# A change to a kernel

A Trainium2 kernel in Tile for eight cores. Each change is traced through the code before it is run; then its result is given, and at the end why.

## The inputs

From the reference program:

~~~python
D_MODEL = 1024
BATCH = 1
SEQ = 2048
DEPTH = 1
DEC_BATCH = 1
DEC_SEQ = 1024
PAST_LEN = 128
CONV_WIDTH = 512
CONV_KERNEL = 31
N_HEADS = 4
HEAD_DIM = 64
V_DIM = 2 * HEAD_DIM
ATTN_WIDTH = N_HEADS * V_DIM
QK_WIDTH = N_HEADS * 2 * HEAD_DIM
ROPE_THETA = 10000.0
Q_BLOCK = 128
ALPHA = (2.0 * DEPTH) ** 0.25
BETA = (8.0 * DEPTH) ** -0.25
LN_EPS = 1e-5
SPLIT_SIZES = (CONV_WIDTH, CONV_WIDTH, CONV_WIDTH,
               QK_WIDTH, QK_WIDTH, ATTN_WIDTH,
               ATTN_WIDTH,
               D_MODEL, D_MODEL)
IN_WIDTH = sum(SPLIT_SIZES)
SPLIT_POINTS = tuple(int(v) for v in np.cumsum(SPLIT_SIZES)[:-1])
kernel_name = "hybrid_conformer_diffattn_encoder"
_first_inputs = setup_float32
_narrow_inputs = setup_float32
~~~

The reference program's inputs, by name, type and shape, before any split over the cores:

~~~text
x_prompt: bfloat16 [1, 2048, 1024]
x_sample: bfloat16 [1, 1024, 1024]
w_in: bfloat16 [1, 1024, 5632]
b_in: bfloat16 [1, 5632]
conv_dw: bfloat16 [1, 31, 512]
conv_dw_b: bfloat16 [1, 512]
conv_ln_g: bfloat16 [1, 512]
conv_ln_b: bfloat16 [1, 512]
w_conv_proj: bfloat16 [1, 512, 1024]
b_conv_proj: bfloat16 [1, 1024]
lam_q1: bfloat16 [1, 64]
lam_k1: bfloat16 [1, 64]
lam_q2: bfloat16 [1, 64]
lam_k2: bfloat16 [1, 64]
subln_g: bfloat16 [1, 128]
w_attn_o: bfloat16 [1, 512, 1024]
w_out: bfloat16 [1, 1024, 1024]
b_out: bfloat16 [1, 1024]
ln_g: bfloat16 [1, 1024]
ln_b: bfloat16 [1, 1024]
~~~

## The kernel

This version passes the check below. Parts that the changes do not touch are left out, as marked.

~~~python
import math
import ml_dtypes
import numpy as np
import concourse.bass as bass
from concourse import mybir
from concourse.libnrt import PhysicalAddress, get_dma_mask_from_physical
from concourse.libnrt_rust import logical_to_physical_core_id
BF = mybir.dt.bfloat16
F32 = mybir.dt.float32
I32 = mybir.dt.int32
AF = mybir.ActivationFunctionType
ALU = mybir.AluOpType
X = mybir.AxisListType.X
NC = 8
SEQ, DSEQ, D = 2048, 1024, 1024
SP, SS = SEQ // NC, DSEQ // NC
T = SP + SS
HALO = 15
TH = T + 4 * HALO
TAPS = 31
CW = SP + 2 * HALO + SS + 2 * HALO
CN = CW - 2 * HALO
ALPHA = 2.0 ** 0.25
LAM_INIT = 0.2
EPS = 1e-5
OSC = 2.0 ** -20
OCLAMP = 3.0e19 * OSC
SSQ_MAX = 3.4028234663852886e38 * OSC * OSC
GROUPS = [list(range(8))]
C_GA, C_GB, C_CG, C_Q, C_K, C_V, C_AG, C_MC, C_MA = 0, 512, 1024, 1536, 2048, 2560, 3072, 3584, 4608
B_DWB, B_LNG, B_LNB, B_CP, B_SUB = 44, 48, 52, 56, 64
KS = 4 * SS
V1 = 4 * 129
VS = V1 + 4
ARMS = 512
SAFE = 64.0 * 60.0 * 60.0
def input_shard_spec():
    return {}
def _tables():
    bf = ml_dtypes.bfloat16
    inv = 1.0 / np.power(10000.0, np.arange(0, 64, 2, dtype=np.float32) / 64.0)
    inv128 = np.tile(inv, 4)
    tab = np.zeros((NC, 128, 2 * T + 64), dtype=np.float32)
    for r in range(NC):
        pos = np.concatenate([r * SP + np.arange(SP), r * SS + np.arange(SS)]).astype(np.float32)
        ang = inv128[:, None] * pos[None, :]
        tab[r, :, 0:T] = np.cos(ang)
        tab[r, :, T:2 * T] = np.sin(ang)
# ... lines 49 to 67 left out
def kernel(tc, ins, outs):
# ... lines 69 to 72 left out
    pid = nc.sync.partition_id()
    w_in = ins["w_in"][0]
    import contextlib
    with contextlib.ExitStack() as st:
        st.enter_context(tc.manual_schedule())
        def sbp(name, bufs=1):
            return st.enter_context(tc.sbuf_pool(name=name, bufs=bufs))
        cp = sbp("cp")
        wp = sbp("wp", 4)
        ep = sbp("ep", 4)
        tp = sbp("tp", 2)
# ... lines 84 to 88 left out
        def gt(dt=F32, n=512):
            k = mode[1][mode[0] % len(mode[1])]
            mode[0] += 1
            if k == "o":
                return pso.tile([128, n], dt, name="o")
            if k == "s":
                w = pss.tile([128, 2 * n], dt, name="s")
                return w[:, 0:n]
            return pg.tile([128, n], dt, name="g")
        xp, xs = ins["x_prompt"][0], ins["x_sample"][0]
        cst = cp.tile([128, 4, 128], BF, name="cst")
        nc.scalar.dma_start(out=cst[:], in_=cst_d[:])
        ident, perm, bones, omean = cst[:, 0, :], cst[:, 1, :], cst[:, 2, :], cst[:, 3, :]
        def wload(c0, q=None, parts=1):
            t = wp.tile([128, 8, 512], BF, name="w")
            src = w_in[:, c0:c0 + 512].rearrange("(a p) f -> p a f", p=128)
            n = 512 // parts
            for i in range(parts):
                (q or nc.sync).dma_start(out=t[:, :, i * n:(i + 1) * n], in_=src[:, :, i * n:(i + 1) * n])
            return t
        w_gb = wp.tile([128, 8, 512], BF, name="w")
        gsrc = w_in[:, C_GB:C_GB + 512].rearrange("(a p) f -> p a f", p=128)
        xn = cp.tile([128, 3, D], BF, name="xn")
        xh = ep.tile([128, D], BF, name="e")
# ... lines 113 to 122 left out
        brow = cp.tile([128, 128], BF, name="brow")
        nc.vector.memset(brow[:], 0.0)
        def rowload(r0, ap, n):
            nc.gpsimd.dma_start(out=brow[r0:r0 + n, :], in_=ap.rearrange("(n p) -> n p", p=128))
# ... lines 127 to 132 left out
        cdw = cp.tile([TAPS, 512], BF, name="cdw")
        nc.gpsimd.dma_start(out=cdw[:], in_=ins["conv_dw"][0])
        w_ga = wload(C_GA)
        tab = cp.tile([128, 2 * T + 64], BF, name="tab")
# ... lines 137 to 140 left out
        bcst = cp.tile([128, 512 + 3 * D], BF, name="bcst")
        nc.sync.dma_start(out=bcst[:, 0:512], in_=ins["b_in"][0, C_V:C_V + 512].partition_broadcast(128))
        lamv = cp.tile([128, 4, 64], BF, name="lamv")
        for i, n in enumerate(("lam_q1", "lam_k1", "lam_q2", "lam_k2")):
            nc.sync.dma_start(out=lamv[:, i, :], in_=ins[n][0].partition_broadcast(128))
        xT = cp.tile([128, 8, TH], BF, name="xT")
# ... lines 147 to 155 left out
        bT = cp.tile([128, 128], F32, name="bT")
# ... lines 157 to 159 left out
        bTh = cp.tile([128, 128], F32, name="bTh")
        nc.vector.tensor_scalar(bTh[:], in0=bT[:], scalar1=0.5, scalar2=None, op0=ALU.mult)
        cw = cp.tile([128, 4, 32], F32, name="cw")
# ... lines 163 to 166 left out
        agsc = cp.tile([128, 1], F32, name="agsc")
        nc.vector.tensor_scalar(agsc[:], in0=bT[:, B_SUB:B_SUB + 1], scalar1=0.5 * (1.0 - LAM_INIT), scalar2=None, op0=ALU.mult)
        agb = cp.tile([128, 4], F32, name="agb")
        nc.vector.tensor_scalar(agb[:], in0=bT[:, C_AG // 128:C_AG // 128 + 4], scalar1=agsc[:], scalar2=None, op0=ALU.mult)
        cgb = cp.tile([128, 4], F32, name="cgb")
        nc.vector.tensor_scalar(cgb[:], in0=bT[:, C_CG // 128:C_CG // 128 + 4], scalar1=0.25, scalar2=None, op0=ALU.mult)
        mhalf = cp.tile([128, 1], F32, name="mhalf")
        nc.gpsimd.memset(mhalf[:], -0.5)
        def lam_setup():
            lp = sp_.tile([128, 2, 64], F32, name="lp", bufs=1)
            nc.vector.tensor_tensor(lp[:, 0, :], lamv[:, 0, :], lamv[:, 1, :], op=ALU.mult)
            nc.vector.tensor_tensor(lp[:, 1, :], lamv[:, 2, :], lamv[:, 3, :], op=ALU.mult)
            ls = sp_.tile([128, 2], F32, name="ls")
            nc.vector.tensor_reduce(ls[:], in_=lp[:], axis=X, op=ALU.add)
            le = sp_.tile([128, 2], F32, name="le")
            nc.scalar.activation(out=le[:], in_=ls[:], func=AF.Exp)
            nlam = cp.tile([128, 2], F32, name="nlam")
# ... lines 184 to 187 left out
        def proj(wt, j, n):
            ps = gt()
            for k in range(8):
                nc.tensor.matmul(ps[:, 0:n], lhsT=wt[:, k, j * 128:(j + 1) * 128], rhs=xT[:, k, 0:n], start=k == 0, stop=k == 7)
            return ps
        def bcol(c0, j):
            return c0 // 128 + j
        u = cp.tile([128, 4, CW], BF, name="u")
        uh = cp.tile([128, 4, 60], BF, name="uh")
        def glu(a):
            ps = proj(w_gb, a, TH)
            tb = tp.tile([128, 512], F32, name="tb")
            i = bcol(C_GB, a)
            nc.scalar.activation(out=tb[:, 0:TH], in_=ps[:, 0:TH], func=AF.Tanh, scale=0.5, bias=bTh[:, i:i + 1])
            ps = proj(w_ga, a, TH)
            av = tp.tile([128, 512], F32, name="av")
            i = bcol(C_GA, a)
            nc.scalar.activation(out=av[:, 0:TH], in_=ps[:, 0:TH], func=AF.Identity, scale=0.5, bias=bTh[:, i:i + 1])
            nc.vector.scalar_tensor_tensor(u[:, a, 15:15 + SP], in0=tb[:, 0:SP], scalar=1.0, in1=av[:, 0:SP], op0=ALU.add, op1=ALU.mult)
            nc.vector.scalar_tensor_tensor(u[:, a, 301:301 + SS], in0=tb[:, SP:T], scalar=1.0, in1=av[:, SP:T], op0=ALU.add, op1=ALU.mult)
            nc.vector.scalar_tensor_tensor(uh[:, a, :], in0=tb[:, T:TH], scalar=1.0, in1=av[:, T:TH], op0=ALU.add, op1=ALU.mult)
            for j, o in enumerate((0, 15 + SP, 30 + SP, 45 + SP + SS)):
                nc.gpsimd.tensor_tensor(u[:, a, o:o + 15], uh[:, a, j * 15:j * 15 + 15], msk[:, j * 15:j * 15 + 15], op=ALU.mult)
        accs = [tp.tile([128, CN], F32, name=f"acc{a}", bufs=1) for a in range(4)]
        def taps(eng, a):
            acc = accs[a]
            for j in range(TAPS):
                if j == 0:
                    eng.tensor_scalar(acc[:], in0=u[:, a, 0:CN], scalar1=cw[:, a, 0:1], scalar2=bT[:, B_DWB + a:B_DWB + a + 1], op0=ALU.mult, op1=ALU.add)
                else:
                    eng.scalar_tensor_tensor(acc[:], in0=u[:, a, j:j + CN], scalar=cw[:, a, j:j + 1], in1=acc[:], op0=ALU.mult, op1=ALU.add)
                yield
        def taps_pool(a):
            acc = accs[a]
            prs = {}
            def prod(j):
                if j < TAPS:
                    prs[j] = tp.tile([128, CN], F32, name="pr", bufs=3)
                    nc.scalar.activation(out=prs[j][:], in_=u[:, a, j:j + CN], func=AF.Copy, scale=cw[:, a, j:j + 1])
            nc.scalar.activation(out=acc[:], in_=u[:, a, 0:CN], func=AF.Identity, scale=cw[:, a, 0:1], bias=bT[:, B_DWB + a:B_DWB + a + 1])
            prod(1)
            yield
            for j in range(1, TAPS):
                prod(j + 1)
                nc.gpsimd.tensor_tensor(acc[:], acc[:], prs.pop(j)[:], op=ALU.add)
                yield
        vq, pq = [], []
        def run(q, n):
            while n and q:
                g = q.pop(0)
                try:
                    next(g)
                    q.append(g)
                    n -= 1
                except StopIteration:
                    pass
        def vec(n):
            run(vq, n)
        def pvec(n):
            run(pq, n)
        payk = cp.tile([128, 4 * SP], BF, name="payk")
        payv = cp.tile([128, 2 * V1], BF, name="payv")
        pays = cp.tile([128, KS + VS], BF, name="pays")
        qT = cp.tile([128, 4, T], BF, name="qT")
        qst = cp.tile([128, 4], F32, name="qst")
        kP = cp.tile([128, NC, 4 * SP], BF, name="kP")
        vP = cp.tile([128, NC, 2 * V1], BF, name="vP")
        kvS = cp.tile([128, NC, KS + VS], BF, name="kvS")
        pv3 = payv[:].rearrange("p (t h e) -> p t h e", t=2, h=4)
        ps3 = pays[:, KS:KS + V1].rearrange("p (h e) -> p h e", h=4)
        nc.gpsimd.memset(pv3[:, :, :, 128:129], 1.0)
        nc.gpsimd.memset(ps3[:, :, 128:129], 1.0)
        def rope(wt, c0, h, dst, stat):
            ps = proj(wt, h, T)
            kb = tp.tile([128, CN], BF, name="kb")
            i = bcol(c0, h)
            nc.scalar.activation(out=kb[:, 0:T], in_=ps[:, 0:T], func=AF.Identity, bias=bT[:, i:i + 1])
            t1 = tp.tile([128, CN], BF, name="t1")
            nc.vector.tensor_tensor(t1[:, 0:T], kb[:, 0:T], cosT, op=ALU.mult)
            yield
            ps2 = gt()
            nc.tensor.matmul(ps2[:, 0:T], lhsT=perm, rhs=kb[:, 0:T], start=True, stop=True)
            t2 = tp.tile([128, CN], BF, name="t2")
            nc.vector.tensor_tensor(t2[:, 0:T], ps2[:, 0:T], sinT, op=ALU.mult)
# ... lines 272 to 274 left out
            sq = tp.tile([128, CN], BF, name="sq")
# ... lines 276 to 278 left out
            ps4 = gt()
            nc.tensor.matmul(ps4[:, 0:T], lhsT=bones, rhs=sq[:, 0:T], start=True, stop=True)
            nc.vector.tensor_reduce(stat, in_=ps4[:, 0:T], axis=X, op=ALU.max)
            yield
        def vproj(t):
            ps = gt()
            for k in range(8):
                nc.tensor.matmul(ps[:], lhsT=xT[:, k, t * 128:(t + 1) * 128], rhs=w_v[:, k, :], start=k == 0, stop=k == 7)
            dst = pv3[:, t, :, 0:128] if t < 2 else ps3[:, :, 0:128]
            nc.vector.tensor_tensor(dst, ps[:].rearrange("p (h e) -> p h e", h=4), bcst[:, 0:512].rearrange("p (h e) -> p h e", h=4), op=ALU.add)
        kst = cp.tile([128, 4], F32, name="kst")
        for a in range(4):
            glu(a)
            if a == 0:
                pq.append(taps_pool(0))
            else:
                vq.append(taps(nc.vector, a))
                vec(4 if a < 3 else 1)
                pvec(3)
        w_q = wload(C_Q)
        w_cg = wload(C_CG)
        kr = []
        for h in range(4):
            kr.append(rope(w_k, C_K, h, [(payk[:, h * SP:(h + 1) * SP], 0, SP), (pays[:, h * SS:(h + 1) * SS], SP, SS)], kst[:, h:h + 1]))
            next(kr[h])
            if h >= 1:
                next(kr[h - 1])
            vec(1)
            pvec(1)
        w_ag = wload(C_AG)
        with tc.collective(replica_groups=GROUPS, shared_outs=[kP[:], vP[:], kvS[:]], sems=3) as cc:
            incs = []
            def bcast(n, o, i):
                incs.append(cc.remote_dma_broadcast_einops(o[:], i[:], remote_sem=cc.sems[n], repeat="R p f -> S p R f"))
            vproj(0)
            next(kr[3])
            vec(2)
            next(kr[0])
            next(kr[1])
            bcast(0, kP, payk)
            vproj(1)
            vec(2)
            bcast(1, vP, payv)
            next(kr[0])
            next(kr[1])
            next(kr[2])
            next(kr[3])
            vproj(2)
            vec(1)
            next(kr[2])
            next(kr[3])
            nc.vector.tensor_scalar(pays[:, KS + V1:KS + V1 + 4], in0=kst[:], scalar1=1.02, scalar2=None, op0=ALU.mult)
            bcast(2, kvS, pays)
            for n, o in enumerate((kP, vP, kvS)):
                cc.wait_inc(cc.sems[n], incs[n], acquire=[o[:]])
        wms = [wload(C_MC)]
        for i, n in enumerate(("b_out", "ln_g", "ln_b")):
            nc.sync.dma_start(out=bcst[:, 512 + i * D:512 + (i + 1) * D], in_=ins[n][0].partition_broadcast(128))
        b_out, ln_g, ln_b = (bcst[:, 512 + i * D:512 + (i + 1) * D] for i in range(3))
        qr = []
        for h in range(4):
            qr.append(rope(w_q, C_Q, h, [(qT[:, h, :], 0, T)], qst[:, h:h + 1]))
            next(qr[h])
            if h >= 1:
                next(qr[h - 1])
            vec(1)
            pvec(1)
        wms.append(wload(C_MC + 512))
        nlam = lam_setup()
        cg = cp.tile([128, 4, T], BF, name="cg")
        ag = cp.tile([128, 4, T], BF, name="ag")
        def gate(wt, c0, j, dst, hscale, hbias):
            ps = proj(wt, j, T)
            t = tp.tile([128, 512], F32, name="tb")
            i = bcol(c0, j)
            nc.scalar.activation(out=t[:, 0:T], in_=ps[:, 0:T], func=AF.Tanh, scale=0.5, bias=bTh[:, i:i + 1])
            hh = tp.tile([128, 512], F32, name="av")
            nc.scalar.activation(out=hh[:, 0:T], in_=ps[:, 0:T], func=AF.Identity, scale=hscale, bias=hbias)
            nc.vector.scalar_tensor_tensor(dst, in0=t[:, 0:T], scalar=1.0, in1=hh[:, 0:T], op0=ALU.add, op1=ALU.mult)
        sig = cp.tile([128, 16, T], BF, name="sig")
        oc = cp.tile([128, 3, 4, 128], F32, name="oc")
        ss = cp.tile([128, 3, 4], F32, name="ss")
        slow = cp.tile([128, 3, 4, 128], BF, name="slow")
        nc.gpsimd.memset(slow[:], 0.0)
        flagf = cp.tile([128, 1], F32, name="flagf")
        esc = cp.tile([128, 1], F32, name="esc")
        flagt = cp.tile([1, 1], I32, name="flagt")
        oT = cp.tile([128, 4, T], BF, name="oT")
        ones = cp.tile([1, 128], BF, name="ones")
        nc.gpsimd.memset(ones[:], 1.0)
        kP4 = kP[:].rearrange("p r (h t) -> p r h t", h=4)
        kS4 = kvS[:, :, 0:KS].rearrange("p r (h t) -> p r h t", h=4)
        vP5 = vP[:].rearrange("p r (t h e) -> p r t h e", t=2, h=4)
        vS5 = kvS[:, :, KS:KS + V1].rearrange("p r (t h e) -> p r t h e", t=1, h=4)
        kmb = sp_.tile([128, 1], BF, name="kmb")
        def flag1():
            km = sp_.tile([128, 4], F32, name="km")
            nc.vector.tensor_reduce(km[:], in_=kvS[:, :, KS + V1:KS + V1 + 4].rearrange("p r h -> p h r"), axis=X, op=ALU.max)
            nc.vector.tensor_tensor(km[:], km[:], qst[:], op=ALU.mult)
            km1 = sp_.tile([128, 1], F32, name="km1")
            nc.vector.tensor_reduce(km1[:], in_=km[:], axis=X, op=ALU.max)
            nc.vector.tensor_scalar(kmb[:], in0=km1[:], scalar1=1.02, scalar2=None, op0=ALU.mult)
        def flag2():
            psf = gt(BF, 1024)
            nc.tensor.transpose(psf[0:1, 0:128], kmb[:], ident)
            kmx = sp_.tile([1, 1], BF, name="kmx")
            nc.vector.tensor_reduce(kmx[:], in_=psf[0:1, 0:128], axis=X, op=ALU.max)
            nc.vector.tensor_scalar(flagt[:], in0=kmx[:], scalar1=SAFE, scalar2=None, op0=ALU.is_lt)
            psb = gt()
            nc.tensor.matmul(psb[:, 0:1], lhsT=ones[:], rhs=kmx[:], start=True, stop=True)
            nc.vector.tensor_scalar(flagf[:], in0=psb[:, 0:1], scalar1=SAFE, scalar2=None, op0=ALU.is_lt)
            nc.vector.tensor_scalar(esc[:], in0=flagf[:], scalar1=0.125, scalar2=None, op0=ALU.mult)
        def geom(prompt):
            nq = SP if prompt else SS
            k4, v5 = (kP4, vP5) if prompt else (kS4, vS5)
            return nq, 0 if prompt else SP, k4, v5, nq // 128, 512 // nq
        def evac(o, eng):
            oe = tp.tile([128, 258], F32, name="oe")
            (nc.scalar.copy if eng else nc.vector.tensor_copy)(oe[:], o[:, 0:258])
            return oe
        def normalize(oe, t, h):
            o2 = oe[:].rearrange("p (c e) -> p c e", c=2)
            r = sp_.tile([128, 2], F32, name="r")
            nc.vector.reciprocal(r[:].rearrange("p (c o) -> p c o", o=1), o2[:, :, 128:129])
            nc.vector.tensor_tensor(r[:], r[:], nlam[:], op=ALU.mult)
            tmp = sp_.tile([128, 128], F32, name="otmp", bufs=2)
            nc.vector.tensor_scalar(tmp[:], in0=o2[:, 1, 0:128], scalar1=r[:, 1:2], scalar2=None, op0=ALU.mult)
            nc.vector.scalar_tensor_tensor(oc[:, t, h, :], in0=o2[:, 0, 0:128], scalar=r[:, 0:1], in1=tmp[:], op0=ALU.mult, op1=ALU.add)
            nc.vector.tensor_scalar(oc[:, t, h, :], in0=oc[:, t, h, :], scalar1=OCLAMP, scalar2=-OCLAMP, op0=ALU.min, op1=ALU.max)
        def fin_sq(t0, t1, h):
            for t in range(t0, t1):
                sq = sp_.tile([128, 128], F32, name="osq", bufs=2)
                nc.scalar.activation(out=sq[:], in_=oc[:, t, h, :], func=AF.Square, accum_out=ss[:, t, h:h + 1])
        fins = {}
        def fin_stat(t0, t1, h):
            n = t1 - t0
            fin = sp_.tile([128, 2], F32, name="fin")
            rr = sp_.tile([128, 2], F32, name="rr")
            nc.vector.tensor_scalar(fin[:, 0:n], in0=ss[:, t0:t1, h], scalar1=SSQ_MAX, scalar2=None, op0=ALU.is_le)
            nc.vector.tensor_scalar(rr[:, 0:n], in0=ss[:, t0:t1, h], scalar1=1.0 / 128.0, scalar2=EPS * OSC * OSC, op0=ALU.mult, op1=ALU.add)
            nc.gpsimd.tensor_tensor(rr[:, 0:n], rr[:, 0:n], mhalf[:].to_broadcast([128, n]), op=ALU.pow)
            fins[0] = (fin, rr)
        def fin_on(t0, t1, h, fast=True):
            fin, rr = fins[0]
            n = t1 - t0
            if fast:
                nc.vector.scalar_tensor_tensor(rr[:, 0:n], in0=rr[:, 0:n], scalar=flagf[:], in1=fin[:, 0:n], op0=ALU.mult, op1=ALU.mult)
                on = tp.tile([128, 2, 128], BF, name="on")
            else:
                nc.vector.tensor_tensor(rr[:, 0:n], rr[:, 0:n], fin[:, 0:n], op=ALU.mult)
                on = slow[:, t0:t1, h, :]
            for t in range(t0, t1):
                nc.scalar.activation(out=on[:, t - t0, :], in_=oc[:, t, h, :], func=AF.Copy, scale=rr[:, t - t0:t - t0 + 1])
            fins[1] = on
        def fin_tr(t0, t1, h):
            on = fins[1]
            ps = gt()
            for t in range(t0, t1):
                o = ps[:, (t - t0) * 128:(t - t0 + 1) * 128]
                nc.tensor.matmul(o, lhsT=on[:, t - t0, :], rhs=ident, start=True, stop=False)
                nc.tensor.matmul(o, lhsT=slow[:, t, h, :], rhs=ident, start=False, stop=True)
            c = slice(t0 * 128, t1 * 128)
            nc.vector.tensor_tensor(oT[:, h, c], ps[:, 0:(t1 - t0) * 128], ag[:, h, c], op=ALU.mult)
        def fallback():
            flag = nc.values_load(flagt[0:1, 0:1], min_val=0, max_val=1)
            with tc.If(flag == 0):
                for prompt in (False, True):
                    nq, q0, k4, v5, nqt, per = geom(prompt)
                    nr = 4 // nqt
                    ng = NC // nr
                    t0 = 0 if prompt else 2
                    for h in range(4):
                        for qt in range(nqt):
                            o = pso.tile([128, 512], F32, name="o")
                            for c in range(2):
                                ch = slice(c * 64, c * 64 + 64)
                                lq = qT[ch, h, q0 + qt * 128:q0 + (qt + 1) * 128]
                                mx = sp_.tile([128, 4], F32, name="mx")
                                def scores(g):
                                    s = pg.tile([128, 512], F32, name="g")
                                    nc.tensor.matmul(s[:].rearrange("p (r t) -> p r t", r=nr), lhsT=lq, rhs=k4[ch, g * nr:(g + 1) * nr, h, :], start=True, stop=True)
                                    return s
                                for g in range(ng):
                                    s = scores(g)
                                    nc.vector.tensor_reduce(mx[:, g:g + 1], in_=s[:], axis=X, op=ALU.max)
                                nm = sp_.tile([128, 1], F32, name="nm")
                                nc.vector.tensor_reduce(nm[:], in_=mx[:, 0:ng], axis=X, op=ALU.max)
                                nc.vector.tensor_scalar(nm[:], in0=nm[:], scalar1=-0.125, scalar2=None, op0=ALU.mult)
                                for g in range(ng):
                                    s = scores(g)
                                    e = ep.tile([128, 2, 512], BF, name="e")
                                    nc.scalar.activation(out=e[:, 0, :], in_=s[:], func=AF.Exp, scale=0.125, bias=nm[:])
                                    pt = pg.tile([128, 1024], BF, name="g")
                                    for b in range(4):
                                        nc.tensor.transpose(pt[:, b * 128:(b + 1) * 128], e[:, 0, b * 128:(b + 1) * 128], ident)
                                    nc.vector.tensor_copy(e[:, 1, :], pt[:, 0:512])
                                    for b in range(4):
                                        r, tt = g * nr + b // nqt, b % nqt
                                        nc.tensor.matmul(o[:, c * 129:(c + 1) * 129], lhsT=e[:, 1, b * 128:(b + 1) * 128], rhs=v5[:, r, tt, h, :], start=c == 0 and g == 0 and b == 0, stop=c == 1 and g == ng - 1 and b == 3, skip_group_check=True)
                            normalize(evac(o, 0), t0 + qt, h)
                        fin_sq(t0, t0 + nqt, h)
                        fin_stat(t0, t0 + nqt, h)
                        fin_on(t0, t0 + nqt, h, fast=False)
        def xn_items():
            nc.gpsimd.tensor_scalar(b_out, in0=b_out, scalar1=1.0 / ALPHA, scalar2=None, op0=ALU.mult)
            yield
            for t in range(3):
                nc.gpsimd.tensor_tensor(xn[:, t, :], xn[:, t, :], b_out, op=ALU.add)
                yield
        pq.append(xn_items())
        for j in range(4):
# ... lines 490 to 495 left out
            elif j == 2:
                next(qr[0])
                next(qr[2])
            else:
                next(qr[1])
                next(qr[3])
            vec(2)
            pvec(1)
        wms.append(wload(C_MA))
        for j in range(4):
            gate(w_ag, C_AG, j, ag[:, j, :], agsc[:], agb[:, j:j + 1])
            if j == 0:
                next(qr[2])
            elif j == 1:
                next(qr[3])
            elif j == 2:
                flag1()
            else:
                flag2()
            vec(2)
            pvec(1)
        wms.append(wload(C_MA + 512))
        fallback()
        mode[1] = "g"
        mps = [None]
        def mgate_half(i):
            g = i // 2
            if i % 2 == 0:
                mps[0] = gt()
            ps = mps[0]
            for k in range(4 * (i % 2), 4 * (i % 2) + 4):
                nc.tensor.matmul(ps[:, 0:T], lhsT=wms[g // 4][:, k, (g % 4) * 128:(g % 4 + 1) * 128], rhs=xT[:, k, 0:T], start=k == 0, stop=k == 7)
            if i % 2 == 1:
                t = tp.tile([128, 512], F32, name="tb")
                c = bcol(C_MC, g)
                nc.scalar.activation(out=t[:, 0:T], in_=ps[:, 0:T], func=AF.Tanh, scale=0.5, bias=bTh[:, c:c + 1])
                nc.gpsimd.tensor_scalar(sig[:, g, :], in0=t[:, 0:T], scalar1=0.5, scalar2=0.5, op0=ALU.mult, op1=ALU.add)
        uf = u[:, :, 0:T]
        ln = {}
        def ln_copy():
            ln["cb"] = []
            for a in range(4):
                cb = tp.tile([128, CN], BF, name="t2" if a % 2 else "sq")
                nc.gpsimd.tensor_copy(cb[:], accs[a][:])
                ln["cb"].append(cb)
        def ln_mean():
            psm = gt()
            for a in range(4):
                nc.tensor.matmul(psm[:, 0:CN], lhsT=omean, rhs=ln["cb"][a][:], start=a == 0, stop=a == 3)
            mean = tp.tile([128, CN], F32, name="mean", bufs=1)
            nc.vector.tensor_copy(mean[:], psm[:, 0:CN])
            for a in range(4):
                nc.vector.tensor_tensor(accs[a][:], accs[a][:], mean[:], op=ALU.subtract)
        def ln_sq():
            ln["sq"] = []
            for a in range(4):
                sq = tp.tile([128, CN], BF, name="kb" if a % 2 else "t1")
                if a % 2:
                    nc.scalar.activation(out=sq[:], in_=accs[a][:], func=AF.Square)
                else:
                    nc.gpsimd.tensor_tensor(sq[:], accs[a][:], accs[a][:], op=ALU.mult)
                ln["sq"].append(sq)
        def ln_var():
            psv = gt()
            for s, o in enumerate((0, 128, SP + 30)):
                for a in range(4):
                    nc.tensor.matmul(psv[:, s:s + 1], lhsT=ln["sq"][a][:, o:o + 128], rhs=omean[:, 0:1], start=a == 0, stop=a == 3)
            rv = sp_.tile([128, 3], F32, name="rv")
            nc.vector.tensor_scalar(rv[:], in0=psv[:, 0:3], scalar1=EPS, scalar2=None, op0=ALU.add)
            nc.gpsimd.tensor_tensor(rv[:], rv[:], mhalf[:].to_broadcast([128, 3]), op=ALU.pow)
            ln["rv"] = rv
        def ln_diag():
            rv = ln["rv"]
            nc.vector.tensor_scalar(rv[:], in0=rv[:], scalar1=512.0, scalar2=None, op0=ALU.mult)
            ln["dr"] = []
            for s in range(3):
                dr = tp.tile([128, 128], BF, name="dr", bufs=3)
                nc.vector.tensor_scalar(dr[:], in0=ident, scalar1=rv[:, s:s + 1], scalar2=None, op0=ALU.mult)
                ln["dr"].append(dr)
        def ln_rstd():
            psr = gt()
            for s in range(3):
                nc.tensor.matmul(psr[:, s * 128:(s + 1) * 128], lhsT=omean, rhs=ln["dr"][s][:], start=True, stop=True)
            rst = tp.tile([128, T], BF, name="rst", bufs=1)
            nc.vector.tensor_copy(rst[:], psr[:, 0:T])
            ln["rst"] = rst
        def ln_hat(a):
            rst = ln["rst"]
            gcol, bc = bT[:, B_LNG + a:B_LNG + a + 1], bT[:, B_LNB + a:B_LNB + a + 1]
            xhat = tp.tile([128, T], BF, name="xhat")
            nc.vector.tensor_tensor(xhat[:, 0:SP], accs[a][:, 0:SP], rst[:, 0:SP], op=ALU.mult)
            nc.vector.tensor_tensor(xhat[:, SP:T], accs[a][:, SP + 30:CN], rst[:, SP:T], op=ALU.mult)
            hl = tp.tile([128, T], BF, name="hl", bufs=4)
            nc.vector.tensor_scalar(hl[:], in0=xhat[:], scalar1=gcol, scalar2=bc, op0=ALU.mult, op1=ALU.add)
            ln["hl", a] = hl
        def ln_tanh(a):
            hl = ln["hl", a]
            t = tp.tile([128, 512], F32, name="av")
            nc.scalar.activation(out=t[:, 0:T], in_=hl[:], func=AF.Tanh, scale=0.5)
            nc.vector.scalar_tensor_tensor(hl[:], in0=t[:, 0:T], scalar=1.0, in1=hl[:], op0=ALU.add, op1=ALU.mult)
            nc.vector.tensor_tensor(uf[:, a, :], hl[:], cg[:, a, :], op=ALU.mult)
        mc = sig[:, 0:8, :]
        wl = {}
        def load_cp():
            wl["cp"] = wp.tile([128, 4, D], BF, name="w")
            nc.sync.dma_start(out=wl["cp"][:], in_=ins["w_conv_proj"][0].rearrange("(a p) f -> p a f", p=128))
        def load_ao():
            wl["ao"] = wp.tile([128, 4, D], BF, name="w")
            nc.sync.dma_start(out=wl["ao"][:], in_=ins["w_attn_o"][0].rearrange("(a p) f -> p a f", p=128))
        def load_o(hf):
            wl[hf] = wp.tile([128, 8, 512], BF, name="w")
            nc.sync.dma_start(out=wl[hf][:], in_=ins["w_out"][0][:, hf * 512:(hf + 1) * 512].rearrange("(a p) f -> p a f", p=128))
        def yconv(d):
            ps = gt()
            for k in range(4):
                nc.tensor.matmul(ps[:, 0:T], lhsT=wl["cp"][:, k, d * 128:(d + 1) * 128], rhs=uf[:, k, :], start=k == 0, stop=k == 3)
            nc.vector.scalar_tensor_tensor(mc[:, d, :], in0=ps[:, 0:T], scalar=bT[:, B_CP + d:B_CP + d + 1], in1=sig[:, d, :], op0=ALU.add, op1=ALU.mult)
        mg = cp.tile([128, 8, T], BF, name="mg")
        def yattn(d, c0, n):
            c = slice(c0, c0 + n)
            ps = gt()
            for k in range(4):
                nc.tensor.matmul(ps[:, 0:n], lhsT=wl["ao"][:, k, d * 128:(d + 1) * 128], rhs=oT[:, k, c], start=k == 0, stop=k == 3)
            ya = tp.tile([128, T], BF, name="ya")
            nc.vector.tensor_tensor(ya[:, 0:n], ps[:, 0:n], sig[:, 8 + d, c], op=ALU.mult)
            nc.vector.tensor_tensor(mg[:, d, c], ya[:, 0:n], mc[:, d, c], op=ALU.add)
        epst = cp.tile([128, 1], F32, name="epst")
        nc.gpsimd.memset(epst[:], EPS)
        def out_tile(t):
            z = [tp.tile([128, 512], F32, name=n) for n in ("tb", "av")]
            bs = sp_.tile([128, 2, 6], F32, name="bs")
            for hf in range(2):
                ps = gt()
                for k in range(8):
                    nc.tensor.matmul(ps[:], lhsT=mg[:, k, t * 128:(t + 1) * 128], rhs=wl[hf][:, k, :], start=k == 0, stop=k == 7)
                nc.vector.scalar_tensor_tensor(z[hf][:], in0=xn[:, t, hf * 512:(hf + 1) * 512], scalar=ALPHA, in1=ps[:], op0=ALU.mult, op1=ALU.add)
                nc.vector.bn_stats(out=bs[:, hf, :], in_=z[hf][:])
            mv = sp_.tile([128, 2], F32, name="mv")
            nc.vector.bn_aggr(out=mv[:], in_=bs[:])
            rs = sp_.tile([128, 2], F32, name="rs")
            nc.scalar.activation(out=rs[:, 0:1], in_=mv[:, 1:2], func=AF.Sqrt, bias=epst[:])
            nc.vector.reciprocal(rs[:, 0:1], rs[:, 0:1])
            nc.vector.tensor_scalar(rs[:, 1:2], in0=mv[:, 0:1], scalar1=rs[:, 0:1], scalar2=-1.0, op0=ALU.mult, op1=ALU.mult)
            ob = ep.tile([128, D], BF, name="e")
            for hf in range(2):
                s = slice(hf * 512, (hf + 1) * 512)
                nc.scalar.activation(out=ob[:, s], in_=z[hf][:], func=AF.Identity, scale=rs[:, 0:1], bias=rs[:, 1:2])
                nc.vector.tensor_tensor(ob[:, s], ob[:, s], ln_g[:, s], op=ALU.mult)
                nc.vector.tensor_tensor(ob[:, s], ob[:, s], ln_b[:, s], op=ALU.add)
            return ob
        def gather(obs):
            gas = [x[:, :, 0:D] for x in (kP, vP, kvS)]
            with tc.collective(replica_groups=GROUPS, shared_outs=gas, sems=3) as cc:
                for arm in tc.SwitchCoreId([mybir.EngineType.Pool], n=ARMS):
                    rank = arm.logical % NC
                    chip = [logical_to_physical_core_id(arm.logical - rank + r, arm.node_id_4) for r in range(NC)]
                    to = PhysicalAddress.from_phys(chip[0], node_id=arm.node_id_4)
                    masks = [get_dma_mask_from_physical(p, chip[0]) for p in chip]
                    for i, (t, ob) in enumerate(obs):
                        cc.remote_dma(gas[i][:, rank, :], ob[:], remote_sem=cc.sems[i], pid=to.pnc, routing_id=to.rid, dma_engine_mask=masks[rank])
                    if rank == 0:
                        for i in range(len(obs)):
                            cc.wait_inc(cc.sems[i], sum(m.bit_count() for m in masks), acquire=[gas[i]])
            for i, (t, ob) in enumerate(obs):
                if t < 2:
                    dst = outs[0][0].rearrange("(r i p) f -> i p r f", r=NC, i=2)[t]
                else:
                    dst = outs[1][0].rearrange("(r p) f -> p r f", r=NC)
                nc.sync.dma_start(out=dst, in_=gas[i])
        later = {}
        def at(n, f, *a):
            later.setdefault(n, []).append((f, a))
        seq = [(False, h, g, 2) for h in range(4) for g in range(2)] + [(True, h, g, 8) for h in range(4) for g in range(8)]
        halves = [n for n, (p, h, g, ng) in enumerate(seq) if not p or g < 6]
        at(9, load_cp)
        at(19, load_ao)
        at(30, load_o, 0)
        at(39, load_o, 1)
        L0 = 26
        at(L0, vec, 200)
        at(L0, ln_copy)
        at(L0 + 2, ln_mean)
        at(L0 + 4, ln_sq)
        at(L0 + 6, ln_var)
        at(L0 + 7, ln_diag)
        at(L0 + 8, ln_rstd)
        for a in range(4):
            at(L0 + 9 + a, ln_hat, a)
            at(L0 + 10 + a, ln_tanh, a)
        def qk(n):
            prompt, h, g, ng = seq[n]
            nq, q0, k4, v5, nqt, per = geom(prompt)
            s = pss.tile([128, 2, per, nq], F32, name="s")
            for i in range(per):
                r, tt = divmod(g * per + i, nqt)
                for c in range(2):
                    nc.tensor.matmul(s[:, c, i, :], lhsT=k4[c * 64:c * 64 + 64, r, h, tt * 128:(tt + 1) * 128], rhs=qT[c * 64:c * 64 + 64, h, q0:q0 + nq], start=True, stop=True)
            e = ep.tile([128, 2, per, nq], BF, name="e")
            nc.scalar.activation(out=e[:], in_=s[:], func=AF.Exp, scale=esc[:])
            return e
        os = {}
        def pv(n, e, now):
            prompt, h, g, ng = seq[n]
            nq, q0, k4, v5, nqt, per = geom(prompt)
            if g == 0:
                os[0] = [pso.tile([128, 512], F32, name="o") for _ in range(nqt)]
            for i in range(per):
                r, tt = divmod(g * per + i, nqt)
                for qt in range(nqt):
                    for c in range(2):
                        nc.tensor.matmul(os[0][qt][:, c * 129:(c + 1) * 129], lhsT=e[:, c, i, qt * 128:(qt + 1) * 128], rhs=v5[:, r, tt, h, :], start=g == 0 and i == 0 and c == 0, stop=g == ng - 1 and i == per - 1 and c == 1, skip_group_check=True)
            if g == ng - 1:
                t0 = 0 if prompt else 2
                oes = [evac(os[0][qt], qt) for qt in range(nqt)]
                for qt in range(nqt):
                    normalize(oes[qt], t0 + qt, h)
                for i, f in enumerate((fin_sq, fin_stat, fin_on, fin_tr)):
                    at(now + 1 + i + i // 3, f, t0, t0 + nqt, h)
        def events(n):
            for f, a in later.pop(n, []):
                f(*a)
        prev = None
        for n in range(len(seq)):
# ... lines 719 to 725 left out
            vec(2)
            pvec(1)
        n = len(seq)
        pv(n - 1, prev, n)
        mode[1] = "gs"
# ... lines 731 to 735 left out
        mode[1] = "gosgos"
        for d in range(8):
            yattn(d, SP, SS)
        obs = [(2, out_tile(2))]
        for d in range(8):
            yattn(d, 0, SP)
        for t in range(2):
            obs.append((t, out_tile(t)))
        gather(obs)
~~~

## The check

Each version is built for the chip and then run in the instruction-level simulator with its race detector on. The run must end, and the outputs must be finite and agree with the reference within bounds. A version can fail by a data race, a semaphore race, a deadlock, NaN or inf, wrong values, a read of memory that it has not written, or a refusal by the build. The simulator fills memory that was never written with NaN and refuses most reads of bytes that still belong to an earlier tile. Tile gives a tile its slot at its first write; tiles of one tag take their slots in the order in which the code first writes them, while other ready work may be reordered; a deadlock over slots is found when the kernel is built.

## Change 1, to the kernel above

~~~diff
--- before.py
+++ after.py
@@ -31,7 +31,8 @@
 B_DWB, B_LNG, B_LNB, B_CP, B_SUB = 44, 48, 52, 56, 64
 KS = 4 * SS
 V1 = 4 * 129
-VS = V1 + 4
+VP = 2 * V1 + 4
+PTAPS = 8
 ARMS = 512
 SAFE = 64.0 * 60.0 * 60.0
 def input_shard_spec():
@@ -199,6 +200,7 @@
             tb = tp.tile([128, 512], F32, name="tb")
             i = bcol(C_GB, a)
             nc.scalar.activation(out=tb[:, 0:TH], in_=ps[:, 0:TH], func=AF.Tanh, scale=0.5, bias=bTh[:, i:i + 1])
+            pvec(1)
             ps = proj(w_ga, a, TH)
             av = tp.tile([128, 512], F32, name="av")
             i = bcol(C_GA, a)
@@ -209,25 +211,33 @@
             for j, o in enumerate((0, 15 + SP, 30 + SP, 45 + SP + SS)):
                 nc.gpsimd.tensor_tensor(u[:, a, o:o + 15], uh[:, a, j * 15:j * 15 + 15], msk[:, j * 15:j * 15 + 15], op=ALU.mult)
         accs = [tp.tile([128, CN], F32, name=f"acc{a}", bufs=1) for a in range(4)]
-        def taps(eng, a):
+        def taps(eng, a, n=TAPS):
             acc = accs[a]
-            for j in range(TAPS):
+            for j in range(n):
                 if j == 0:
                     eng.tensor_scalar(acc[:], in0=u[:, a, 0:CN], scalar1=cw[:, a, 0:1], scalar2=bT[:, B_DWB + a:B_DWB + a + 1], op0=ALU.mult, op1=ALU.add)
                 else:
                     eng.scalar_tensor_tensor(acc[:], in0=u[:, a, j:j + CN], scalar=cw[:, a, j:j + 1], in1=acc[:], op0=ALU.mult, op1=ALU.add)
                 yield
-        def taps_pool(a):
-            acc = accs[a]
+        accb = tp.tile([128, CN], F32, name="accb", bufs=1)
+        act_ok = [True]
+        def taps_pool(a, acc, j0, j1, bias):
             prs = {}
             def prod(j):
-                if j < TAPS:
-                    prs[j] = tp.tile([128, CN], F32, name="pr", bufs=3)
-                    nc.scalar.activation(out=prs[j][:], in_=u[:, a, j:j + CN], func=AF.Copy, scale=cw[:, a, j:j + 1])
-            nc.scalar.activation(out=acc[:], in_=u[:, a, 0:CN], func=AF.Identity, scale=cw[:, a, 0:1], bias=bT[:, B_DWB + a:B_DWB + a + 1])
-            prod(1)
+                if j < j1:
+                    prs[j] = tp.tile([128, CN], F32, name="pr")
+                    src = u[:, a, j:j + CN]
+                    if act_ok[0]:
+                        nc.scalar.activation(out=prs[j][:], in_=src, func=AF.Copy, scale=cw[:, a, j:j + 1])
+                    else:
+                        nc.gpsimd.tensor_scalar(prs[j][:], in0=src, scalar1=cw[:, a, j:j + 1], scalar2=None, op0=ALU.mult)
+            if bias:
+                nc.gpsimd.tensor_scalar(acc[:], in0=u[:, a, j0:j0 + CN], scalar1=cw[:, a, j0:j0 + 1], scalar2=bT[:, B_DWB + a:B_DWB + a + 1], op0=ALU.mult, op1=ALU.add)
+            else:
+                nc.gpsimd.tensor_scalar(acc[:], in0=u[:, a, j0:j0 + CN], scalar1=cw[:, a, j0:j0 + 1], scalar2=None, op0=ALU.mult)
+            prod(j0 + 1)
             yield
-            for j in range(1, TAPS):
+            for j in range(j0 + 1, j1):
                 prod(j + 1)
                 nc.gpsimd.tensor_tensor(acc[:], acc[:], prs.pop(j)[:], op=ALU.add)
                 yield
@@ -246,14 +256,14 @@
         def pvec(n):
             run(pq, n)
         payk = cp.tile([128, 4 * SP], BF, name="payk")
-        payv = cp.tile([128, 2 * V1], BF, name="payv")
-        pays = cp.tile([128, KS + VS], BF, name="pays")
+        payv = cp.tile([128, VP], BF, name="payv")
+        pays = cp.tile([128, KS + V1], BF, name="pays")
         qT = cp.tile([128, 4, T], BF, name="qT")
         qst = cp.tile([128, 4], F32, name="qst")
         kP = cp.tile([128, NC, 4 * SP], BF, name="kP")
-        vP = cp.tile([128, NC, 2 * V1], BF, name="vP")
-        kvS = cp.tile([128, NC, KS + VS], BF, name="kvS")
-        pv3 = payv[:].rearrange("p (t h e) -> p t h e", t=2, h=4)
+        vP = cp.tile([128, NC, VP], BF, name="vP")
+        kvS = cp.tile([128, NC, KS + V1], BF, name="kvS")
+        pv3 = payv[:, 0:2 * V1].rearrange("p (t h e) -> p t h e", t=2, h=4)
         ps3 = pays[:, KS:KS + V1].rearrange("p (h e) -> p h e", h=4)
         nc.gpsimd.memset(pv3[:, :, :, 128:129], 1.0)
         nc.gpsimd.memset(ps3[:, :, 128:129], 1.0)
@@ -290,11 +300,11 @@
         for a in range(4):
             glu(a)
             if a == 0:
-                pq.append(taps_pool(0))
+                pq.append(taps_pool(0, accs[0], 0, TAPS, True))
             else:
-                vq.append(taps(nc.vector, a))
+                vq.append(taps(nc.vector, a, TAPS - PTAPS if a == 1 else TAPS))
                 vec(4 if a < 3 else 1)
-                pvec(3)
+                pvec(1)
         w_q = wload(C_Q)
         w_cg = wload(C_CG)
         kr = []
@@ -317,23 +327,23 @@
             next(kr[1])
             bcast(0, kP, payk)
             vproj(1)
-            vec(2)
-            bcast(1, vP, payv)
+            vec(1)
             next(kr[0])
             next(kr[1])
             next(kr[2])
             next(kr[3])
             vproj(2)
-            vec(1)
             next(kr[2])
             next(kr[3])
-            nc.vector.tensor_scalar(pays[:, KS + V1:KS + V1 + 4], in0=kst[:], scalar1=1.02, scalar2=None, op0=ALU.mult)
+            nc.vector.tensor_scalar(payv[:, 2 * V1:VP], in0=kst[:], scalar1=1.02, scalar2=None, op0=ALU.mult)
+            vec(2)
+            bcast(1, vP, payv)
             bcast(2, kvS, pays)
             for n, o in enumerate((kP, vP, kvS)):
                 cc.wait_inc(cc.sems[n], incs[n], acquire=[o[:]])
-        wms = [wload(C_MC)]
+        wms = [wload(C_MC, nc.gpsimd)]
         for i, n in enumerate(("b_out", "ln_g", "ln_b")):
-            nc.sync.dma_start(out=bcst[:, 512 + i * D:512 + (i + 1) * D], in_=ins[n][0].partition_broadcast(128))
+            nc.gpsimd.dma_start(out=bcst[:, 512 + i * D:512 + (i + 1) * D], in_=ins[n][0].partition_broadcast(128))
         b_out, ln_g, ln_b = (bcst[:, 512 + i * D:512 + (i + 1) * D] for i in range(3))
         qr = []
         for h in range(4):
@@ -361,19 +371,19 @@
         slow = cp.tile([128, 3, 4, 128], BF, name="slow")
         nc.gpsimd.memset(slow[:], 0.0)
         flagf = cp.tile([128, 1], F32, name="flagf")
-        esc = cp.tile([128, 1], F32, name="esc")
+        flk = []
         flagt = cp.tile([1, 1], I32, name="flagt")
         oT = cp.tile([128, 4, T], BF, name="oT")
         ones = cp.tile([1, 128], BF, name="ones")
         nc.gpsimd.memset(ones[:], 1.0)
         kP4 = kP[:].rearrange("p r (h t) -> p r h t", h=4)
         kS4 = kvS[:, :, 0:KS].rearrange("p r (h t) -> p r h t", h=4)
-        vP5 = vP[:].rearrange("p r (t h e) -> p r t h e", t=2, h=4)
+        vP5 = vP[:, :, 0:2 * V1].rearrange("p r (t h e) -> p r t h e", t=2, h=4)
         vS5 = kvS[:, :, KS:KS + V1].rearrange("p r (t h e) -> p r t h e", t=1, h=4)
         kmb = sp_.tile([128, 1], BF, name="kmb")
         def flag1():
             km = sp_.tile([128, 4], F32, name="km")
-            nc.vector.tensor_reduce(km[:], in_=kvS[:, :, KS + V1:KS + V1 + 4].rearrange("p r h -> p h r"), axis=X, op=ALU.max)
+            nc.vector.tensor_reduce(km[:], in_=vP[:, :, 2 * V1:VP].rearrange("p r h -> p h r"), axis=X, op=ALU.max)
             nc.vector.tensor_tensor(km[:], km[:], qst[:], op=ALU.mult)
             km1 = sp_.tile([128, 1], F32, name="km1")
             nc.vector.tensor_reduce(km1[:], in_=km[:], axis=X, op=ALU.max)
@@ -384,10 +394,11 @@
             kmx = sp_.tile([1, 1], BF, name="kmx")
             nc.vector.tensor_reduce(kmx[:], in_=psf[0:1, 0:128], axis=X, op=ALU.max)
             nc.vector.tensor_scalar(flagt[:], in0=kmx[:], scalar1=SAFE, scalar2=None, op0=ALU.is_lt)
+            flk.append(kmx)
+        def flag3():
             psb = gt()
-            nc.tensor.matmul(psb[:, 0:1], lhsT=ones[:], rhs=kmx[:], start=True, stop=True)
+            nc.tensor.matmul(psb[:, 0:1], lhsT=ones[:], rhs=flk[0][:], start=True, stop=True)
             nc.vector.tensor_scalar(flagf[:], in0=psb[:, 0:1], scalar1=SAFE, scalar2=None, op0=ALU.is_lt)
-            nc.vector.tensor_scalar(esc[:], in0=flagf[:], scalar1=0.125, scalar2=None, op0=ALU.mult)
         def geom(prompt):
             nq = SP if prompt else SS
             k4, v5 = (kP4, vP5) if prompt else (kS4, vS5)
@@ -428,7 +439,7 @@
                 nc.vector.tensor_tensor(rr[:, 0:n], rr[:, 0:n], fin[:, 0:n], op=ALU.mult)
                 on = slow[:, t0:t1, h, :]
             for t in range(t0, t1):
-                nc.scalar.activation(out=on[:, t - t0, :], in_=oc[:, t, h, :], func=AF.Copy, scale=rr[:, t - t0:t - t0 + 1])
+                nc.gpsimd.tensor_scalar(on[:, t - t0, :], in0=oc[:, t, h, :], scalar1=rr[:, t - t0:t - t0 + 1], scalar2=None, op0=ALU.mult)
             fins[1] = on
         def fin_tr(t0, t1, h):
             on = fins[1]
@@ -508,15 +519,19 @@
                 next(qr[2])
             elif j == 1:
                 next(qr[3])
+                flag1()
             elif j == 2:
-                flag1()
+                flag2()
             else:
-                flag2()
-            vec(2)
+                flag3()
+            vec(2 if j != 3 else 0)
             pvec(1)
         wms.append(wload(C_MA + 512))
+        act_ok[0] = False
         fallback()
+        nc.vector.tensor_scalar(qT[:], in0=qT[:], scalar1=flagf[:], scalar2=None, op0=ALU.mult)
         mode[1] = "g"
+        pq.append(taps_pool(1, accb, TAPS - PTAPS, TAPS, False))
         mps = [None]
         def mgate_half(i):
             g = i // 2
@@ -544,11 +559,12 @@
                 nc.tensor.matmul(psm[:, 0:CN], lhsT=omean, rhs=ln["cb"][a][:], start=a == 0, stop=a == 3)
             mean = tp.tile([128, CN], F32, name="mean", bufs=1)
             nc.vector.tensor_copy(mean[:], psm[:, 0:CN])
-            for a in range(4):
-                nc.vector.tensor_tensor(accs[a][:], accs[a][:], mean[:], op=ALU.subtract)
-        def ln_sq():
+            ln["mean"] = mean
             ln["sq"] = []
-            for a in range(4):
+        def ln_sub(a):
+            nc.vector.tensor_tensor(accs[a][:], accs[a][:], ln["mean"][:], op=ALU.subtract)
+        def ln_sq(a):
+            if True:
                 sq = tp.tile([128, CN], BF, name="kb" if a % 2 else "t1")
                 if a % 2:
                     nc.scalar.activation(out=sq[:], in_=accs[a][:], func=AF.Square)
@@ -616,9 +632,9 @@
             ps = gt()
             for k in range(4):
                 nc.tensor.matmul(ps[:, 0:n], lhsT=wl["ao"][:, k, d * 128:(d + 1) * 128], rhs=oT[:, k, c], start=k == 0, stop=k == 3)
-            ya = tp.tile([128, T], BF, name="ya")
+            ya = tp.tile([128, SP], BF, name="ya")
             nc.vector.tensor_tensor(ya[:, 0:n], ps[:, 0:n], sig[:, 8 + d, c], op=ALU.mult)
-            nc.vector.tensor_tensor(mg[:, d, c], ya[:, 0:n], mc[:, d, c], op=ALU.add)
+            nc.gpsimd.tensor_tensor(mg[:, d, c], ya[:, 0:n], mc[:, d, c], op=ALU.add)
         epst = cp.tile([128, 1], F32, name="epst")
         nc.gpsimd.memset(epst[:], EPS)
         def out_tile(t):
@@ -643,25 +659,24 @@
                 nc.vector.tensor_tensor(ob[:, s], ob[:, s], ln_g[:, s], op=ALU.mult)
                 nc.vector.tensor_tensor(ob[:, s], ob[:, s], ln_b[:, s], op=ALU.add)
             return ob
-        def gather(obs):
-            gas = [x[:, :, 0:D] for x in (kP, vP, kvS)]
-            with tc.collective(replica_groups=GROUPS, shared_outs=gas, sems=3) as cc:
-                for arm in tc.SwitchCoreId([mybir.EngineType.Pool], n=ARMS):
-                    rank = arm.logical % NC
-                    chip = [logical_to_physical_core_id(arm.logical - rank + r, arm.node_id_4) for r in range(NC)]
-                    to = PhysicalAddress.from_phys(chip[0], node_id=arm.node_id_4)
-                    masks = [get_dma_mask_from_physical(p, chip[0]) for p in chip]
-                    for i, (t, ob) in enumerate(obs):
-                        cc.remote_dma(gas[i][:, rank, :], ob[:], remote_sem=cc.sems[i], pid=to.pnc, routing_id=to.rid, dma_engine_mask=masks[rank])
-                    if rank == 0:
-                        for i in range(len(obs)):
-                            cc.wait_inc(cc.sems[i], sum(m.bit_count() for m in masks), acquire=[gas[i]])
-            for i, (t, ob) in enumerate(obs):
+        gas = [x[:, :, 0:D] for x in (kP, vP, kvS)]
+        def send(cc, obs):
+            for arm in tc.SwitchCoreId([mybir.EngineType.Pool], n=ARMS):
+                rank = arm.logical % NC
+                chip = [logical_to_physical_core_id(arm.logical - rank + r, arm.node_id_4) for r in range(NC)]
+                to = PhysicalAddress.from_phys(chip[0], node_id=arm.node_id_4)
+                masks = [get_dma_mask_from_physical(p, chip[0]) for p in chip]
+                for t, ob in obs:
+                    cc.remote_dma(gas[t][:, rank, :], ob[:], remote_sem=cc.sems[t], pid=to.pnc, routing_id=to.rid, dma_engine_mask=masks[rank])
+                if rank == 0:
+                    for t, ob in obs:
+                        cc.wait_inc(cc.sems[t], sum(m.bit_count() for m in masks), acquire=[gas[t]])
+            for t, ob in obs:
                 if t < 2:
                     dst = outs[0][0].rearrange("(r i p) f -> i p r f", r=NC, i=2)[t]
                 else:
                     dst = outs[1][0].rearrange("(r p) f -> p r f", r=NC)
-                nc.sync.dma_start(out=dst, in_=gas[i])
+                nc.sync.dma_start(out=dst, in_=gas[t])
         later = {}
         def at(n, f, *a):
             later.setdefault(n, []).append((f, a))
@@ -671,17 +686,23 @@
         at(19, load_ao)
         at(30, load_o, 0)
         at(39, load_o, 1)
-        L0 = 26
-        at(L0, vec, 200)
-        at(L0, ln_copy)
+        L0 = 24
+        def conv_end():
+            vec(200)
+            pvec(200)
+            nc.vector.tensor_tensor(accs[1][:], accs[1][:], accb[:], op=ALU.add)
+        at(L0 - 1, conv_end)
+        at(L0 + 0, ln_copy)
         at(L0 + 2, ln_mean)
-        at(L0 + 4, ln_sq)
+        for a in range(4):
+            at(L0 + 2 + a // 2, ln_sub, a)
+            at(L0 + 3 + a // 2, ln_sq, a)
         at(L0 + 6, ln_var)
         at(L0 + 7, ln_diag)
-        at(L0 + 8, ln_rstd)
+        at(L0 + 9, ln_rstd)
         for a in range(4):
-            at(L0 + 9 + a, ln_hat, a)
-            at(L0 + 10 + a, ln_tanh, a)
+            at(L0 + 10 + a, ln_hat, a)
+            at(L0 + 11 + a, ln_tanh, a)
         def qk(n):
             prompt, h, g, ng = seq[n]
             nq, q0, k4, v5, nqt, per = geom(prompt)
@@ -691,7 +712,7 @@
                 for c in range(2):
                     nc.tensor.matmul(s[:, c, i, :], lhsT=k4[c * 64:c * 64 + 64, r, h, tt * 128:(tt + 1) * 128], rhs=qT[c * 64:c * 64 + 64, h, q0:q0 + nq], start=True, stop=True)
             e = ep.tile([128, 2, per, nq], BF, name="e")
-            nc.scalar.activation(out=e[:], in_=s[:], func=AF.Exp, scale=esc[:])
+            nc.scalar.activation(out=e[:], in_=s[:], func=AF.Exp, scale=0.125)
             return e
         os = {}
         def pv(n, e, now):
@@ -736,9 +757,9 @@
         mode[1] = "gosgos"
         for d in range(8):
             yattn(d, SP, SS)
-        obs = [(2, out_tile(2))]
-        for d in range(8):
-            yattn(d, 0, SP)
-        for t in range(2):
-            obs.append((t, out_tile(t)))
-        gather(obs)
+        ob = out_tile(2)
+        with tc.collective(replica_groups=GROUPS, shared_outs=gas, sems=3) as cc:
+            send(cc, [(2, ob)])
+            for d in range(8):
+                yattn(d, 0, SP)
+            send(cc, [(t, out_tile(t)) for t in range(2)])
~~~

### Trace

1. Hunks, in order.
 - Constants: `VS` goes; `VP = 2*V1+4 = 1036` and `PTAPS = 8` come.
 - `glu`: a `pvec(1)` between its two projections.
 - Taps: `taps` takes a count. `taps_pool` takes a range and an accumulator, multiplies on ACT or GpSimd by `act_ok`, and tag "pr" drops from `bufs=3` to the pool's 2. `accb` is new.
 - Payload: the four k statistics move from `pays` to `payv`; `bcast(1)` is later.
 - `wload(C_MC)` and the rows `b_out`, `ln_g` and `ln_b` load through the gpsimd queue.
 - `esc` goes; `flag2` splits into `flag2` and `flag3`; `flag1` to `flag3` run at j = 1, 2, 3; `qT` is multiplied by `flagf`; Exp uses 0.125.
 - `fin_on` and the `mg` add move to GpSimd; `ya` shrinks to 256 columns.
 - The layer norm events are split and shifted; `conv_end` is added.
 - The gather becomes two `send` calls in one collective, with buffers and semaphores indexed by t.
 Partly left out: `_tables`, `lam_setup`, `rope`, and the head of the cg gate loop.

2. Are the moved statistics written before they travel? KS = 512, V1 = 516. `pv3` covers `payv[:, 0:1032]`: `vproj(0)`, `vproj(1)` and the memset of column 128 fill it. Columns 1032:1036 come from `nc.vector.tensor_scalar(payv[:, 2 * V1:VP], in0=kst[:]`, after the last `next(kr[2])` and `next(kr[3])`. By count each k generator has then had four calls, as before. `bcast(1, vP, payv)` follows, and `flag1` reads `vP[:, :, 2 * V1:VP]` after `cc.wait_inc` acquires vP. `pays` has 1028 columns, all from rope, `vproj(2)` and the memset. Closed.

3. Do the flags have their inputs? `flag1` comes after `next(qr[3])` at j = 1, the same last call that preceded it before, so `qst` is complete. `flk[0]` is appended by `flag2` at j = 2 and read by `flag3` at j = 3. `flagf` exists before `qT` is multiplied. The fallback reads `qT` first, unscaled; the multiply follows it. With the flag at 1 the bf16 product is exact; at 0 the scores are 0, Exp gives 1, and `fin_on` multiplies the fast result by `flagf` = 0. Closed.

4. Engine legality: GpSimd cannot access PSUM (the Trainium skill's PSUM page). The new GpSimd operands are `u`, `cw`, `bT`, `pr`, `acc`, `oc`, `rr`, `ya`, `mc` and `mg`, all SBUF tiles. Legal.

5. Space: `accb` adds 414*4 = 1656 bytes, one fewer "pr" slot returns 1656; two "ya" slots return 512; vP grows 8*4*2 = 64 and kvS returns 64. No growth.

6. Layer norm order. n = 23: `conv_end` drains both queues and adds `accb`. n = 24 copies; n = 26 mean, then sub 0 and 1; n = 27 square 0 and 1, sub 2 and 3; n = 28 square 2 and 3; n = 30, 31, 33 var, diag, rstd; hat 34 to 37, tanh 35 to 38, within 40 trips. `accs[1]` gets 23 taps on Vector and taps 23 to 30 in `accb`: 31 in all. Values hold.

7. Final collective: `gas[t]` is 1024 columns of tiles with 1024, 1036 and 1028. Readers of all three end before it opens. Rank 0 waits on `cc.sems[2]`, then separately on sems 0 and 1, each with the sum of masks. Other ranks send tile 2 without that wait, so rank 0's blocked GpSimd queue holds nobody up. The first send reads columns 256:384 of `mg` through `out_tile(2)`; later `yattn(d, 0, SP)` writes 0:256. The output DMA reads after `acquire=[gas[t]]`. Closed.

8. Do two generators share "pr"? Count calls of `taps_pool(0)`, here A. The `glu` calls at a = 1, 2, 3 give 3, the calls after them 3, the k loop 4, the q loop 4: 14. `xn_items` then joins; the 8 printed calls of the gate loops alternate, so A gets 4 and stands at 18 of 31. `pq.append(taps_pool(1, accb, TAPS - PTAPS, TAPS, False))` adds B while A is unfinished, with product 18 outstanding.

9. Run the slots; `act_ok[0] = False`, so multiplies and adds are all on GpSimd. Let product 18 sit in slot 0.
 - n = 0, A: product 19 takes slot 1; the add of 18 frees slot 0.
 - n = 1: `xn_items` ends uncounted; B initialises `accb` and `prod(24)` takes slot 0. Outstanding: A19, B24.
 - n = 2, A: `prod(20)` needs a third slot. A19 is released by `prs.pop(19)`, an add traced after `prod(20)`; B24 is released by B's add at n = 3.
 Each generator carries one product over its yield and makes the next before consuming it, so two need 1 + 1 + 1 = 3 slots. The pool gives 2.

10. Does anything let A19's add go first? With the multiply on ACT, GpSimd could pass to the add while ACT waited. Here both are on GpSimd, whose queue is strict FIFO by the Trainium skill's TensorE page. The add is data-ready, so a scheduler free to move it ahead of `prod(20)` would free slot 1 and escape. The kernel, however, enters `tc.manual_schedule()`, which indicates the traced order is kept; in that order `prod(20)` waits for an add behind itself in its own queue. This is the one uncertainty.

11. Later trips: B's n = 3 meets the same shape if n = 2 is passed. The first meeting is n = 2, independent of data and core.

12. The values, payloads, flags and semaphores hold. The one fault found is the slot cycle on "pr". It is certain if the traced order is kept on GpSimd and absent if ready adds may overtake. The forecast is a deadlock over slots, found at the build.

Verdict before the run: it deadlocks (chance of passing: 36 in 100).

### Result

The version deadlocked.

~~~text
concourse.bass_interp.DeadlockException: Deadlock detected!
Tile pr_2623 (needed by I-2624, InstTensorScalarPtr from kernel.py::233) is waiting for a slot of tag 'pr' (without tag= or offset=, a tile's tag is its name) of pool 'tp' (bufs=2); all of that tag's slots are held by pr_2553, pr_2586.
Tile tb_2798 (needed by I-2799, InstActivation from kernel.py::546) is waiting for a slot of tag 'tb' (without tag= or offset=, a tile's tag is its name) of pool 'tp' (bufs=2); all of that tag's slots are held by tb_2641, tb_2718.
Tile w_3189 (needed by I-3190, InstDMACopy from kernel.py::620) is waiting for a slot of tag 'w' (without tag= or offset=, a tile's tag is its name) of pool 'wp' (bufs=4); all of that tag's slots are held by w_2887, w_645, w_762, w_854.
If the tiles on a line above must be live at the same time, raise bufs= for their tag or give some of them another tag.
Core 0, ins I-2625, InstTensorTensor from kernel.py::242 deadlocked waiting for instruction I-2624, InstTensorScalarPtr from kernel.py::233 to start in instruction I-2625
Core 0, ins I-2643, InstTensorScalarPtr from kernel.py::547 deadlocked waiting for instruction I-2625, InstTensorTensor from kernel.py::242 to start in instruction I-2643
Core 0, ins I-2658, InstTensorScalarPtr from kernel.py::233 deadlocked waiting for instruction I-2643, InstTensorScalarPtr from kernel.py::547 to start in instruction I-2658
Core 0, ins I-2658, InstTensorScalarPtr from kernel.py::233 deadlocked waiting for instruction I-2624, InstTensorScalarPtr from kernel.py::233 to start in instruction I-2658
Core 0, ins I-2659, InstTensorTensor from kernel.py::242 deadlocked waiting for instruction I-2658, InstTensorScalarPtr from kernel.py::233 to start in instruction I-2659
Core 0, ins I-2697, InstTensorTensor from kernel.py::430 deadlocked waiting for instruction I-2659, InstTensorTensor from kernel.py::242 to start in instruction I-2697
[cut]
~~~

## Trying a fix

Step 9 found this, and step 10's queue order holds: pr_2553 and pr_2586 are the two carried products, pr_2623 the third; the add I-2625 stands behind multiply I-2624. Once both share GpSimd, each generator should make a product only when its add needs it, using two slots.

~~~diff
--- before.py
+++ after.py
@@ -236,8 +236,12 @@
             else:
                 nc.gpsimd.tensor_scalar(acc[:], in0=u[:, a, j0:j0 + CN], scalar1=cw[:, a, j0:j0 + 1], scalar2=None, op0=ALU.mult)
-            prod(j0 + 1)
+            if act_ok[0]:
+                prod(j0 + 1)
             yield
             for j in range(j0 + 1, j1):
-                prod(j + 1)
+                if act_ok[0]:
+                    prod(j + 1)
+                elif j not in prs:
+                    prod(j)
                 nc.gpsimd.tensor_tensor(acc[:], acc[:], prs.pop(j)[:], op=ALU.add)
                 yield
~~~

After `act_ok[0]` turns False, generator 0 carries at most its one product from before, and generator 1 carries none over a yield, so 1 + 1 = 2 slots suffice. Every tap is still added once and no space is added. The waits on `tb` and `w` look like followers of the blocked GpSimd queue. What remains is a fault hidden behind this one, perhaps in the moved layer norm events or the split final collective. Chance of passing: 79 in 100.

The patched version passed the check.

The run confirms that two slots suffice when a product on GpSimd is made only for its own add; the patched version was not run on a chip. It cures the fault. It gives up making a GpSimd product one step ahead and keeps the rest of the change. Another place is `prs[j] = tp.tile([128, CN], F32, name="pr")`: `bufs=3` would hold the third product, for 1664 more bytes per partition; this was not run. The waits on `tb` and `w` did not stop the build again.

## Why change 1 failed

A tile's slot is free only when its readers are done, and in the traced order an add cannot pass the product ahead of it in GpSimd's queue. The message bears this out: the add I-2625 waits for the product I-2624 to start.

Before the change one generator used the tag, with three slots and its products on ACT, so the carried product and the next one always fitted.

On a chip. The build stops while the instructions are being ordered, so no program exists and nothing reaches a chip.

The trace in hindsight. The forecast was right, by the true cause. Step 9 decided it: "two need 1 + 1 + 1 = 3 slots". Step 8's count of 14, then 18 steps, recounts correctly.

Step 7 is false in "rank 0's blocked GpSimd queue": `cc.wait_inc` executes nothing by default and holds no engine; later accesses to `gas[t]` wait. Its order conclusion survives.

Step 4's operand list omits `on`, the new GpSimd output in `fin_on`; it too is in SBUF.

Step 10's open doubt is settled: the add does not overtake the product. That step had inferred this from the name `tc.manual_schedule()`. Step 2 rests on `rope`, and steps 8 and 9 on gate-loop and main-loop lines, partly left out. No second fault was named, and the patched version showed none.

To carry over. When generators that allocate one tile ahead share a tag and start to interleave, count one slot per carried tile plus one for the next, and compare with `bufs`. A count above `bufs` deadlocks only where every instruction that could free a slot stands behind the one that waits for it, in the same engine's queue or through other waits; otherwise the next tile merely waits.
